# A change to a kernel

A Trainium2 kernel in Tile. Each change is traced through the code before it is run; then its result is given, and at the end why.

## The inputs

From the reference program:

~~~python
D_MODEL = 1024
BATCH = 1
SEQ = 128
DEPTH = 1
DEC_BATCH = 1
DEC_SEQ = 1024
PAST_LEN = 128
GRID_W = 64
N_DIR = 2
RWKV_HEADS = 8
RWKV_HEAD_DIM = 64
RWKV_WIDTH = RWKV_HEADS * RWKV_HEAD_DIM
DECAY_LORA = 64
ICLR_LORA = 64
GATE_LORA = 128
MLSTM_HEADS = 4
MLSTM_HEAD_DIM = 128
MLSTM_WIDTH = MLSTM_HEADS * MLSTM_HEAD_DIM
MLSTM_CHUNK = 64
D_FF = 2816
RMS_EPS = 1e-6
RWKV_GN_EPS = 64e-5
MLSTM_GN_EPS = 1e-5
DECAY_SCALE = 0.606531
RWKV_COLS = 3 * RWKV_WIDTH + N_DIR * DECAY_LORA + N_DIR * ICLR_LORA + GATE_LORA
MLSTM_COLS = 4 * MLSTM_WIDTH + 2 * N_DIR * MLSTM_HEADS
GATE_COLS = 2 * D_MODEL
IN_COLS = RWKV_COLS + MLSTM_COLS + GATE_COLS
kernel_name = 'bidir_rwkv7_mlstm_prefix_dit_step'
_first_inputs = setup_inputs
_narrow_inputs = setup_inputs
~~~

The reference program's inputs, by name, type and shape:

~~~text
x_prompt: float32 [1, 128, 1024]
x_sample: float32 [1, 1024, 1024]
c: float32 [1, 1024]
state_rwkv: float32 [1, 1, 2, 8, 64, 64]
state_mlstm_C: float32 [1, 1, 2, 4, 128, 128]
state_mlstm_n: float32 [1, 1, 2, 4, 128]
state_mlstm_m: float32 [1, 1, 2, 4]
c_ctx: float32 [1024]
ada_w: float32 [1, 1024, 6144]
ada_b: float32 [1, 6144]
norm_g: float32 [1, 4, 1024]
w_in: float32 [1, 1024, 6032]
rwkv_mu: float32 [1, 1920]
rwkv_w0: float32 [1, 2, 512]
rwkv_w_up: float32 [1, 2, 64, 512]
rwkv_a0: float32 [1, 2, 512]
rwkv_a_up: float32 [1, 2, 64, 512]
rwkv_g_up: float32 [1, 128, 512]
rwkv_kk_scale: float32 [1, 512]
rwkv_k_a: float32 [1, 512]
rwkv_r_k: float32 [1, 8, 64]
rwkv_lnx_g: float32 [1, 512]
rwkv_lnx_b: float32 [1, 512]
mlstm_conv: float32 [1, 3, 3, 1024]
mlstm_gate_b: float32 [1, 2, 2, 4]
mlstm_gn_g: float32 [1, 512]
w_branch_rwkv: float32 [1, 512, 1024]
w_branch_mlstm: float32 [1, 512, 1024]
w_out: float32 [1, 1024, 1024]
ffn_up: float32 [1, 1024, 5632]
ffn_conv: float32 [1, 3, 3, 2816]
ffn_conv_b: float32 [1, 2816]
ffn_down: float32 [1, 2816, 1024]
~~~

## The kernel

This version passes the check below. Parts that the changes do not touch are left out, as marked.

~~~python
from contextlib import ExitStack
import numpy as np
import concourse.bass as bass
import concourse.tile as tile
from concourse import mybir
F32 = mybir.dt.float32
F32R = mybir.dt.float32r
AF = mybir.ActivationFunctionType
ALU = mybir.AluOpType
PSUM = bass.MemoryType.PSUM
DRAM = bass.MemoryType.DRAM
T = 1152
NB = 9
G3 = 384
D = 1024
LC = 64
# ... lines 17 to 30 left out
        for j in (-1, 0, 1):
            if i == 0 and j == 0:
                continue
            wt = w(3 * (i + 1) + j + 1)
            r0, r1 = max(0, -i), min(16, 16 - i)
            c0, c1 = max(0, -j), min(64, 64 - j)
            o = out[:, r0:r1, c0:c1]
            v.scalar_tensor_tensor(o, img[:, r0 + i:r1 + i, c0 + j:c1 + j], wt, o, op0=ALU.mult, op1=ALU.add)
            if i == 0:
                o = acc[:, max(0, -j):128 - max(0, j)]
                v.scalar_tensor_tensor(o, raw[:, max(0, j):128 - max(0, -j)], wt, o, op0=ALU.mult, op1=ALU.add)
def tile_kernel(tc, A, O, dbg=None, stop=None):
    with ExitStack() as ctx:
# ... lines 44 to 54 stand in the diff
            return dbg[name]
# ... lines 56 to 70 stand in the diff
    pst = [ExitStack()]
    def banks(**kw):
        pst[0].close()
        pst[0] = ExitStack()
        for nm, n in kw.items():
            rings[nm] = pst[0].enter_context(tc.tile_pool(name=nm, bufs=n, space=PSUM))
    def psg(shape, name="pg"):
        return rings["pg"].tile(shape, F32, tag="pg", name=name)
    def pss(shape, name="ps"):
        return rings["ps"].tile(shape, F32, tag="ps", name=name)
    def psf(shape, name="pf"):
        return rings["pf"].tile(shape, F32, tag="pf", name=name)
    ctx.callback(lambda: pst[0].close())
    banks(pg=3, ps=5)
    def xrows(b):
        return A["x_prompt"][0] if b == 0 else A["x_sample"][0][128 * (b - 1):128 * b]
# ... lines 87 to 92 left out
    bond = dram("bond", [4, 128, T])
    sgdd = dram("sgdd", [128, T])
    yrd = dram("yrd", [4, 128, T])
    qkd = dram("qkd", [NB, 128, 8, 128])
    vmd = dram("vmd", [NB, 128, 4, 128])
    sod = dram("sod", [NB, 128, 4, 128])
    gtd = dram("gtd", [16, T])
    red = dram("red", [2, 36, 2])
    mpd = dram("mpd", [2, 4, NB])
# ... lines 102 to 105 left out
    x1d = dram("x1d", [NB, 128, D])
    wp = pool("wp", 2)
    zsc = ExitStack()
    zst = [pool("zst", 3, zsc)]
    st0 = ExitStack()
    awp = pool("awp", 3, st0)
    xp = pool("xin", 1, st0)
    crp = pool("crp", 1, st0)
    cr = crp.tile([128, 8, 2], F32, name="cr")
    dma(cr[:, :, 0], A["c_ctx"].rearrange("(p k) -> p k", k=8))
    dma(cr[:, :, 1], A["c"][0].rearrange("(p k) -> p k", k=8))
    xts = []
    def load_x(b):
        xt = xp.tile([128, D], F32, name="xt", tag="xt", bufs=NB)
        dma(xt, xrows(b))
        xts.append(xt)
    ident = cst.tile([128, 128], F32, name="ident")
    gp.memset(ident, 0.0)
    gp.affine_select(ident, ident, pattern=[[-1, 128]], compare_op=ALU.not_equal, fill=1.0, base=0,
                     channel_multiplier=1)
    sel = cst.tile([128, 2], F32, name="sel")
    gp.memset(sel, 0.0)
    for j in range(4):
        gp.affine_select(sel, sel, pattern=[[-1, 2]], compare_op=ALU.not_equal, fill=1.0, base=-32 * j,
                         channel_multiplier=1)
    eps6 = cst.tile([128, 1], F32, name="eps6")
    gp.memset(eps6, 1e-6)
    mhalf = cst.tile([128, 8], F32, name="mhalf")
    gp.memset(mhalf, -0.5)
    par = cst.tile([128, 512], F32, name="par")
    off = {}
    prow = pool("prow", 1, st0)
    def load_params(b0, b1, dma_, row):
        rows = {b: row[:, 128 * (b - b0):128 * (b - b0) + 128] for b in range(b0, b1)}
        gp.memset(row[:, 0:128 * (b1 - b0)], 0.0)
        pos = 0
        for item in PARAM_ROWS:
            if item is None:
# ... lines 144 to 146 left out
            ap = A[nm]
# ... lines 148 to 159 left out
        for b in range(b0, b1):
            pt = psg([128, 128], "ptpar")
            pe.transpose(pt, rows[b], ident)
            v.tensor_copy(par[:, 128 * b:128 * b + 128], pt)
    load_params(0, 1, pdma, prow.tile([128, 128], F32, name="prow"))
# ... lines 165 to 168 left out
    gp.memset(ones, 1.0)
    blk = cst.tile([128, 128], F32, name="blk")
    gp.memset(blk, 0.0)
    gp.memset(blk[0:64, 0:64], 1.0)
    gp.memset(blk[64:128, 64:128], 1.0)
    msk = cst.tile([128, 2, 128], F32, name="msk")
    gp.memset(msk, 1.0)
    for h in range(2):
        r = slice(64 * h, 64 * h + 64)
        for d in range(2):
            for inc in range(2):
                sgn = 1 if d == 0 else -1
                gp.affine_select(msk[r, d, 64 * inc:64 * inc + 64], msk[r, d, 64 * inc:64 * inc + 64],
                                 pattern=[[sgn, 64]], compare_op=ALU.is_ge, fill=0.0,
# ... lines 183 to 188 left out
    wa = A["ada_w"][0].rearrange("(p k) n -> p k n", k=8)
    def mod_cols(c0, n, na, aw_, rowpool, ps_):
        rows = []
        for c in range(c0, c0 + n, 512):
# ... lines 193 to 203 left out
            rows.append(row)
        nb = n // 128
        pt = ps_([128, nb, 2], "pmt")
# ... lines 207 to 209 left out
        v.tensor_tensor(modT[:, b0:b0 + nb, :], pt,
                        P("ada_b", b0, nb).unsqueeze(2).to_broadcast([128, nb, 2]), op=ALU.add)
    def ng(i):
        return P("norm_g", 8 * i, 8).unsqueeze(2).to_broadcast([128, 8, 2])
# ... lines 214 to 219 left out
    wa2 = A["ada_w"][0][:, 0:2 * D].rearrange("(p k) (a n) -> p k a n", k=8, a=2)
    def mods1(f):
        aw = awp.tile([128, 8, 2, 128], F32, name="aw")
        dma(aw, wa2[:, :, :, 128 * f:128 * f + 128])
        pm = pss([128, 256], "pmod")
# ... lines 225 to 231 left out
    def mods1b(f, row):
        pt = pss([128, 2, 2], "pmt")
        for j in range(2):
            pe.matmul(pt[:, j, :], row[:, 128 * j:128 * j + 128], sel, start=True, stop=True)
        v.tensor_tensor(modT[:, f:f + 9:8, :], pt, par[:, off["ada_b"] + f:off["ada_b"] + f + 9:8].unsqueeze(2)
                        .to_broadcast([128, 2, 2]), op=ALU.add)
        v.scalar_tensor_tensor(sc1[:, f, :], modT[:, 8 + f, :], 1.0, P("norm_g", f).to_broadcast([128, 2]),
                               op0=ALU.add, op1=ALU.mult)
    def rstd_of(src, dst, eps, n):
        s.activation(dst, src, AF.Sqrt, bias=eps[:src.shape[0]], scale=1.0 / n)
        v.reciprocal(dst, dst)
    ssx = crp.tile([128, NB], F32, name="ssx")
    def norm_x(g):
        g3 = slice(3 * g, 3 * g + 3)
        for b in range(3 * g, 3 * g + 3):
            sq = xp.tile([128, D], F32, name="sq", tag="sq", bufs=2)
            if g == 1:
                v.scalar_tensor_tensor(sq, xts[b], 1.0, xts[b], op0=ALU.mult, op1=ALU.mult,
                                       accum_out=ssx[:, b:b + 1])
# ... lines 251 to 255 left out
    def mod_x(g, fs=range(8)):
        for f in fs:
# ... lines 258 to 263 left out
            for a, b, c in ((0, 1, 0), (1, 3, 1)) if g == 0 else ((0, 3, 1),):
# ... lines 265 to 267 left out
                else:
                    s.activation(hf[:, a:b], pt[:, a:b], AF.Identity, scale=sc1[:, f, c:c + 1],
                                 bias=sh1[:, f, c:c + 1])
# ... lines 271 to 305 left out
        pt = (ps_ or psg)([128, G3])
# ... lines 307 to 363 left out
        for (w2, _), pt in zip(first, pts):
# ... lines 365 to 367 left out
    for (_, ev), pt in zip(first, pts):
# ... lines 369 to 408 left out
    def solve(r, d, e, spare=None):
# ... lines 410 to 416 left out
        X = Xf.rearrange("n (i c) -> n i c", c=32)
# ... lines 418 to 445 left out
    def zm_o(f):
        so = stage()
# ... lines 448 to 451 left out
    def zm_v(f):
# ... lines 453 to 457 left out
        for q in range(3):
            pt = pss([128, 3, 128], "ptvm")
            for j in range(3):
                b = 3 * q + j
                pe.transpose(pt[:, j, :], vf[:, 128 * b:128 * b + 128], ident)
            s.activation(vs[:, G3 * q:G3 * q + G3], pt.rearrange("p a b -> p (a b)"), AF.Copy)
        adma(vmd[:, :, f, :].rearrange("b p t -> p b t"), vs.rearrange("p (b t) -> p b t", t=128))
    def zm_qk(f):
# ... lines 466 to 473 left out
        adma(qkd[:, :, f, :].rearrange("b p t -> p b t"), acc.rearrange("p (b t) -> p b t", t=128))
    def wl_pos(d, g):
        if d == 0:
            return [(slice(6 * g, 6 * g + 6), slice(0, 6), None)]
        if g == 0:
            return [(slice(0, 2), slice(0, 2), -1), (slice(14, 18), slice(2, 6), -1)]
        return [(slice(14 - 6 * g + 0, 20 - 6 * g), slice(0, 6), -1)]
    FILL = [[(zm_o, 0), (zm_qk, 0), (zm_gates, 0), (zm_qk, 1)],
# ... lines 482 to 485 left out
    for p in range(4):
        pc = slice(128 * p, 128 * p + 128)
        wraw = stage()[:, 0:512]
        wup = [pp.tile([128, 4, 128], F32R, name=f"wup{i}", tag=f"wup{i}") for i in range(2)]
        for i, nm in enumerate(("rwkv_w_up", "rwkv_a_up")):
            for h in range(2):
                dma(wraw[64 * h:64 * h + 64, 256 * i:256 * i + 256].rearrange("r (d c) -> r d c", d=2),
                    A[nm][0][:, :, pc].rearrange("d r c -> r d c"))
# ... lines 494 to 503 left out
        sq = pp.tile([128, T], F32, name="sqk", tag="zmisc")
        s.activation(sq, kt, AF.Square, scale=P("rwkv_kk_scale", p))
        for g in range(3):
            gs = slice(G3 * g, G3 * g + G3)
            pt = pss([128, G3], "ptss")
            pe.matmul(pt, blk, sq[:, gs], start=True, stop=True)
# ... lines 510 to 515 left out
        for d in range(2):
# ... lines 517 to 519 left out
            for g in range(3):
                gs = slice(G3 * g, G3 * g + G3)
                pt = pss([128, G3], "ptw")
                for i in range(2):
                    pe.matmul(pt, wup[i][:, d], twd[d][:, gs], start=(i == 0), stop=(i == 1))
                s.activation(cs_[:, gs], pt, AF.Sigmoid, bias=P("rwkv_w0", 4 * d + p))
                pt = pss([128, G3], "pta")
                for i in range(2):
                    pe.matmul(pt, wup[i][:, 2 + d], zad[d][:, gs], start=(i == 0), stop=(i == 1))
                s.activation(at_[:, gs], pt, AF.Sigmoid, bias=P("rwkv_a0", 4 * d + p))
            for g in range(3):
                gs = slice(G3 * g, G3 * g + G3)
                cg = slice(6 * g, 6 * g + 6)
# ... lines 533 to 545 left out
                for n, c, st in wl_pos(d, g):
                    v.tensor_copy(WL[:, n, d, p:p + 1] if st is None else WL[:, n, d, p:p + 1][:, ::st],
# ... lines 548 to 567 left out
                pt = pss([128, 6, LC], "ptA")
                for c in range(6):
                    for h in range(2):
                        hr = slice(64 * h, 64 * h + 64)
                        pe.matmul(pt[hr, c, :], BK[hr, c, 0, :], KR[hr, c, 0, :], start=True, stop=True)
# ... lines 573 to 580 left out
            elif p > 0:
                solve(p - 1, d, gp)
            if d == 0:
                fill = iter(FILL[p])
                fn, f = next(fill)
                fn(f)
        vst = pp.tile([128, NB, 128], F32, name="vst", tag="zmisc")
        for q in range(3):
            pt = pss([128, 3, 128], "ptv")
            for j in range(3):
                b = 3 * q + j
                pe.transpose(pt[:, j, :], vt[:, 128 * b:128 * b + 128], ident)
            s.activation(vst[:, 3 * q:3 * q + 3, :], pt, AF.Copy)
        for h in range(2):
            adma(Vd[h, :, p].rearrange("(b t) c -> t b c", t=128), vst[:, :, 64 * h:64 * h + 64])
        v.scalar_tensor_tensor(kds, rt, P("rwkv_r_k", p), kds, op0=ALU.mult, op1=ALU.mult)
        for g in range(3):
            gs = slice(G3 * g, G3 * g + G3)
            pt = pss([128, G3], "ptbn")
            pe.matmul(pt, blk, kds[:, gs], start=True, stop=True)
            v.tensor_tensor(vt[:, gs], pt, vt[:, gs], op=ALU.mult)
        dma(bond[p], vt)
        for fn, f in fill:
            fn(f)
    stp.close()
    if stop in ("prep", "sol"):
        return
    def zg_groups(fs):
# ... lines 609 to 611 left out
        for i, f in enumerate(fs):
# ... lines 613 to 615 left out
            for g in range(3):
# ... lines 617 to 624 left out
                s.activation(sg[:, G3 * g:G3 * g + G3], pt, AF.Tanh, scale=0.5)
                if g == 2:
                    adma(sgz[f], sg)
                yield
    def fill(n):
        for _ in range(n):
            next(zq, None)
    banks(pg=2, ps=3, pf=3)
    zsc.close()
    zst[0] = pool("zst2", 2, zsc)
    mpc = ExitStack()
    yhp = pool("yh", 1, mpc)
    ysum = yhp.tile([128, NCH, 4, 64], F32, name="ysum", tag="yh")
# ... lines 638 to 646 stand in the diff
        for i in range(2):
# ... lines 648 to 654 stand in the diff
    def new_suv(n):
        suv = cp.tile([128, 2, 2, 2, 4, LC], F32, name="suv", tag="suv", bufs=2)
        for d in range(2):
            c = ORDER[n][d]
            for h in range(2):
                r = slice(64, 128) if h == 0 else slice(0, 64)
                src = Vd[h, c * LC:c * LC + LC].rearrange("t p n -> t (p n)")
# ... lines 662 to 681 stand in the diff
        c = ORDER[n][d]
        q = Front()
        q.KA = cp.tile([128, 4, 2, 128], F32, name="KA", tag="KA", bufs=4)
        for h in range(2):
            hr = slice(64 * h, 64 * h + 64)
            dma(q.KA[hr, :, h, :], KRd[d, c, :, hr].rearrange("p k n -> k p n"))
        q.BK = cp.tile([128, 4, 128], F32, name="BKs", tag="BKs")
        dma(q.BK, BKd[d, c].rearrange("p k n -> k p n"))
        q.TT = TTs[d][n % 2]
        q.AB = ABs[d][n % 2]
        q.XN = cp.tile([128, 4, 32], F32, name="XN", tag="XN", bufs=4)
        xt = Xtd[d].rearrange("(p c h b) (s t) -> p c h b s t", c=NCH, h=2, b=2, s=32)
        xn = Xnd[d].rearrange("(p c h b) (s t) -> p c h b s t", c=NCH, h=2, b=2, s=32)
        f0 = 32 * d
        for h in range(2):
# ... lines 697 to 699 left out
            pdma(q.XN[64 * h + f0:64 * h + f0 + 32], xn[:, c, h, d].rearrange("p s t -> s p t"))
        return q
    def scores(n, d, q):
        f0 = 32 * d
        f1 = 32 - f0
        sc_ = [psf([128, 4, 128], f"psc{h}") for h in range(2)]
        for p, h, hr in HP:
            pe.matmul(sc_[h][:, p, :], q.BK[hr, p, :], q.KA[hr, p, h, :], start=True, stop=True)
        pt = psf([128, 4, 128], "pbk")
        for p in range(4):
            pe.transpose(pt[:, p, :], q.BK[:, p, :], ident)
        q.A0 = cp.tile([128, 4, 32], F32, name="A0", tag="A0")
        for h in range(2):
            hr = slice(64 * h, 64 * h + 64)
            orr = slice(64 - 64 * h, 128 - 64 * h)
            a0 = 64 * h + f0
            s.activation(q.A0[a0:a0 + 32], sc_[h][a0:a0 + 32, :, f1:f1 + 32], AF.Copy)
            v.tensor_tensor(q.KA[orr, :, h, :], sc_[h][orr], msk[orr, d:d + 1, :].to_broadcast([64, 4, 128]),
                            op=ALU.mult)
            v.tensor_tensor(q.AB[hr, :, h, :], sc_[h][hr, :, 64:128],
                            msk[hr, d:d + 1, 64:128].to_broadcast([64, 4, 64]), op=ALU.mult)
        q.BT = cp.tile([128, 4, 128], F32, name="BT", tag="BT", bufs=3)
        s.activation(q.BT, pt, AF.Copy)
    def merge(qs):
        HT = cp.tile([128, 4, 32], F32, name="HT", tag="HT")
        pt = psf([128, 4, 32], "pmh")
# ... lines 726 to 732 left out
        pt = psf([128, 4, 32], "pmt")
# ... lines 734 to 745 left out
    def back(n, qs, suv, suv_next, parts):
        pt = pss([128, 2, 4, LC], "pP")
        for d, q in enumerate(qs):
            for p, h, hr in HP:
                pe.matmul(pt[hr, d, p, :], q.KA[:, p, h, 0:64], suv[:, d, h, 0, p, :], start=True, stop=True)
        Pm = cp.tile([128, 2, 4, LC], F32, name="Pm", tag="Pm", bufs=1)
        s.activation(Pm, pt, AF.Copy, scale=-1.0)
        next(parts)
        pt = pss([128, 2, 4, LC], "pU")
        for d, q in enumerate(qs):
            for p, h, hr in HP:
                pe.matmul(pt[hr, d, p, :], q.TT[:, p, h, :], Pm[:, d, p, :], start=True, stop=True)
        v.tensor_copy(suv[0:64, :, 0, 1], pt[0:64])
        s.activation(suv[64:128, :, 1, 1], pt[64:128], AF.Copy)
        next(parts)
        pn = pss([128, 2, 4, LC], "pN")
        for d, q in enumerate(qs):
            for p, h, hr in HP:
                pe.matmul(pn[hr, d, p, :], q.BT[:, p, 64 * h:64 * h + 64], suv[:, d, h, 1, p, :],
                          start=True, stop=True)
        sn = cp.tile([128, 2, 4, LC], F32, name="sn", tag="sn2", bufs=1)
        for h in range(2):
            hr = slice(64 * h, 64 * h + 64)
            v.tensor_tensor(sn[hr], pn[hr], suv[hr, :, h, 0], op=ALU.add)
            wl = WL[hr, n].unsqueeze(3).to_broadcast([64, 2, 4, LC])
            v.tensor_tensor(sn[hr] if suv_next is None else suv_next[hr, :, h, 0], sn[hr], wl, op=ALU.mult)
        py = pss([128, 2, 4, LC], "pY")
        for d, q in enumerate(qs):
            for p, h, hr in HP:
                pe.matmul(py[hr, d, p, :], q.KA[:, p, h, 64:128], suv[:, d, h, 0, p, :], start=True, stop=False)
                pe.matmul(py[hr, d, p, :], q.AB[:, p, h, :], suv[:, d, h, 1, p, :], start=False, stop=True)
        for d in range(2):
            c = ORDER[n][d]
            if c not in seen:
                s.activation(ysum[:, c], py[:, d], AF.Copy)
                seen.add(c)
            else:
                v.tensor_tensor(ysum[:, c], py[:, d], ysum[:, c], op=ALU.add)
# ... lines 784 to 796 stand in the diff
        bs = slice(128 * b, 128 * b + 128)
# ... lines 798 to 817 stand in the diff
                for h in range(2):
                    hr = slice(64 * h, 64 * h + 64)
                    pe.matmul(pt[hr, p, 64 * c:64 * c + 64], y[hr, 4 * c + p, :], ident[hr, hr],
                              start=True, stop=True)
        yt = rp.tile([128, 4, 128], F32, name="yt", tag="yt")
        for p in range(4):
            s.activation(yt[:, p, :], pt[:, p, :], AF.Identity, scale=P("rwkv_lnx_g", p), bias=P("rwkv_lnx_b", p))
        gp.tensor_tensor(yt, yt, bon, op=ALU.add)
        pgg = psf([128, 4, 128], "pgg")
# ... lines 827 to 835 stand in the diff
        gp.memset(gi, 0.0)
        gp.memset(gf, 0.0)
        for d in range(2):
            for t_, o in ((gi, 0), (gf, 8)):
                dma(t_[64 * d:64 * d + 36], gtd[o + 4 * d:o + 4 * d + 4].rearrange("h (c t) -> (h c) t", t=128))
        yield
        bb = mg.tile([128, 128], F32, name="bb")
        v.scalar_tensor_tensor(bb, gf, -1.0, gf, op0=ALU.mult, op1=ALU.max)
        s.activation(bb, bb, AF.Exp, scale=-1.0)
        s.activation(bb, bb, AF.Ln, bias=ones[:, 0:1])
        lf = gf
        v.scalar_tensor_tensor(lf, gf, 0.0, bb, op0=ALU.min, op1=ALU.subtract)
        gg = gi
        GG = mg.tile([128, 128], F32, name="GG")
        bG = mg.tile([128, 2], F32, name="bG")
        for d in range(2):
            r = slice(64 * d, 64 * d + 64)
# ... lines 853 to 862 left out
        for d in range(2):
            rr = mg.tile([4, NB, 2], F32, name=f"rr{d}")
            dma(rr, red[d].rearrange("(h c) x -> h c x", c=NB))
            rrs.append(rr)
            m0 = mg.tile([4, 1], F32, name=f"m0{d}")
            dma(m0, A["state_mlstm_m"][0, 0, d].unsqueeze(1))
            m0s.append(m0)
        yield
        for d, (rr, m0) in enumerate(zip(rrs, m0s)):
            mm = mg.tile([4, NB + 2], F32, name=f"mm{d}")
            mpv = mg.tile([4, NB], F32, name=f"mpv{d}")
            v.tensor_scalar(mm[:, 0:1], rr[:, 0, 1:2], 0.0, rr[:, 0, 0:1], op0=ALU.max, op1=ALU.add)
            dma(O["s_m"][0, 0, d].unsqueeze(1), mm[:, 0:1])
            gp.memset(mpv[:, 0:1], 0.0)
# ... lines 877 to 885 left out
        mc = mg.tile([128, 1], F32, name="mc")
        gp.memset(mc, 0.0)
        for d in range(2):
            dma(mc[64 * d:64 * d + 36], mpd[d].rearrange("h c -> (h c)").unsqueeze(1))
        yield
        mx = mg.tile([128, 1], F32, name="mx")
# ... lines 892 to 898 left out
        mcs = mg.tile([128, 1], F32, name="mcs")
        v.tensor_scalar(mcs, mc, LSC, None, op0=ALU.add)
        it = lf
        s.activation(it, Ms, AF.Exp, scale=-1.0, bias=mcs)
        dc = mg.tile([128, 1], F32, name="dc")
        v.tensor_tensor(dc, mc, mx, op=ALU.subtract)
        s.activation(dc, dc, AF.Exp)
        for d in range(2):
            r = slice(64 * d, 64 * d + 36)
            dma(Mrd[0, d], Ms[r])
            dma(Mrd[1, d], it[r])
            dma(dcd[d].unsqueeze(1), dc[r])
        yield
        for i, (t_, o) in enumerate(zip((gg, em, gg), gT)):
            pt = psf([128, 128], "pgt")
            pe.transpose(pt, t_, ident)
            if i == 0:
                v.tensor_scalar(o, pt, LSC, None, op0=ALU.add)
                v.tensor_scalar(gg, gg, mx, None, op0=ALU.subtract)
                s.activation(gg, gg, AF.Exp)
            else:
                v.tensor_copy(o, pt)
        dma(decb, dcd.rearrange("d r -> (d r)").unsqueeze(0).to_broadcast([128, 72]))
        yield
# ... lines 923 to 977 stand in the diff
    mp = pool("ms", 2, mpc)
    mf = pool("mf", 2, mpc)
    mbig = mf.tile([128, 2, 128], F32, name="mbig", bufs=1)
    gp.memset(mbig, 0.0)
    for d in range(2):
        sgn = 1 if d == 0 else -1
        gp.affine_select(mbig[:, d], mbig[:, d], pattern=[[sgn, 128]], compare_op=ALU.is_ge, fill=BIG,
                         base=0, channel_multiplier=-sgn)
    if stop == "yr":
# ... lines 987 to 994 stand in the diff
        return t_[:, 64 * d:64 * d + 36].rearrange("p (h c) -> p h c", c=NB)[:, :, c]
    class Chunk:
        pass
    def mload(d, c):
        q = Chunk()
        q.d, q.c = d, c
        q.qk = mp.tile([128, 8, 128], F32, name="qk", tag="qk", bufs=3)
        dma(q.qk, qkd[c])
        q.MI = mp.tile([128, 2, 4, 128], F32, name="MI", tag="MI", bufs=4)
        for x in range(2):
            src = Mrd[x, d].rearrange("(h c) t -> h c t", c=NB)[:, c, :]
            dma(q.MI[:, x], src.unsqueeze(0).to_broadcast([128, 4, 128]))
        return q
# ... lines 1008 to 1014 stand in the diff
        for h in range(4):
            s.activation(dm[:, h, :], dm[:, h, :], AF.Exp, scale=-1.0, bias=cols(gT[0], d, c)[:, h:h + 1])
        if c not in Ss:
            pp_ = psf([128, 4, 128], "pmP")
            for h in range(4):
                pe.matmul(pp_[:, h, :], q.qk[:, 4 + h, :], q.qk[:, h, :], start=True, stop=True)
            Ss[c] = mp.tile([128, 4, 128], F32, name="S", tag="S", bufs=8)
            s.activation(Ss[c], pp_, AF.Copy)
        pk = psf([128, 4, 128], "pmk")
        for h in range(4):
            pe.transpose(pk[:, h, :], q.qk[:, 4 + h, :], ident)
        q.kw = mp.tile([128, 4, 128], F32, name="kw", tag="kw", bufs=2)
# ... lines 1027 to 1029 left out
        gp.tensor_tensor(qi, q.qk[:, 0:4, :], qi, op=ALU.mult)
    def mback(q, CN):
        d, c = q.d, q.c
        CN2 = mp.tile([128, 4, 130], F32, name="CN", tag=f"CN{d}")
        gp.tensor_tensor(CN2[:, :, 0:129], CN[:, :, 0:129],
                         decb[:, 36 * d:36 * d + 36].rearrange("p (h c) -> p h c", c=NB)[:, :, c]
                         .unsqueeze(2).to_broadcast([128, 4, 129]), op=ALU.mult)
        pn = pair("pmN")
        for h in range(4):
            o = pn[:, h // 2, h % 2, 0:129]
            pe.matmul(o, q.MI[:, 0, h, :], q.vx[:, h, 0:129], start=True, stop=False)
            pe.matmul(o, q.MI[:, 1, h, :], CN[:, h, 0:129], start=False, stop=True)
        pc = pair("pmC")
        for h in range(4):
            pe.matmul(pc[:, h // 2, h % 2, 0:129], q.kw[:, h, :], q.vx[:, h, 0:129], start=True, stop=True)
        den = mp.tile([128, 2, 2], F32, name="den", tag="den")
        dn = pn[:, :, :, 128]
# ... lines 1047 to 1067 stand in the diff
        sq = mf.tile([128, 4, 128], F32, name="sqm", tag="sqm")
        va = mf.tile([128, 4], F32, name="va", tag="va")
        for h in range(4):
            s.activation(sq[:, h, :], h3[:, h, :], AF.Square, bias=mu[:, h:h + 1], accum_out=va[:, h:h + 1])
        v.tensor_scalar(va, va, 1.0 / 128, 1e-5, op0=ALU.mult, op1=ALU.add)
        gp.tensor_tensor(va, va, mhalf[:, 0:4], op=ALU.pow)
        for h in range(4):
            v.tensor_scalar(h3[:, h, :], h3[:, h, :], mu[:, h:h + 1], va[:, h:h + 1], op0=ALU.add, op1=ALU.mult)
        so = mf.tile([128, 4, 128], F32, name="som", tag="sqm")
        dma(so, sod[c])
        yield
        pt = psf([128, 4, 128], "pmf")
        for h in range(4):
            pe.transpose(pt[:, h, :], h3[:, h, :], ident)
        for h in range(4):
            v.scalar_tensor_tensor(so[:, h, :], pt[:, h, :], P("mlstm_gn_g", h), so[:, h, :],
# ... lines 1084 to 1134 stand in the diff
        del fins[0:1]
        for m in half:
            next(m)
        if i + 2 < len(SEQ):
            mfront(qs[i + 2])
        fill(1)
# ... lines 1141 to 1154 stand in the diff
        mpc.close()
        return
    mpc.close()
    zsc.close()
    zst[0] = pool("zst3", 3, zsc)
    with tc.tile_pool(name="br", bufs=1) as bp, tc.tile_pool(name="brl", bufs=2) as bl:
        ys = [bp.tile([128, 2, 4, T], F32R, name="y2" + nm) for nm in "mr"][::-1]
        def load_y(y2, src, dma_):
            for k in range(4):
                yt = stage()
                dma_(yt, src[k])
                s.activation(y2[:, 0, k], yt, AF.Copy)
                v.tensor_tensor(y2[:, 1, k], yt, y2[:, 0, k].bitcast(F32), op=ALU.subtract)
        load_y(ys[0], yrd, pdma)
        fill(80)
        load_y(ys[1], ymd, dma)
        banks(pg=5, ps=3)
        wb = (A["w_branch_rwkv"][0], A["w_branch_mlstm"][0])
        for f in range(8):
            w2 = split_w([kp(w[:, 128 * f:128 * f + 128]) for w in wb], 8, 128)
            mod_cols(128 * (16 + 3 * f), 384, 128,
                     lambda: stage()[:, 0:D].rearrange("p (k n) -> p k n", k=8), bl, pss)
            sgs = []
            for i in range(2):
                t_ = bl.tile([128, T], F32, name=f"sg{i}", tag="sg", bufs=3)
                dma(t_, sgz[8 * i + f])
                sgs.append(t_)
            for g in range(3):
                gs = slice(G3 * g, G3 * g + G3)
# ... lines 1184 to 1188 left out
                gp.tensor_tensor(m, m, sgs[1][:, gs], op=ALU.add)
# ... lines 1190 to 1192 left out
    zsc.close()
# ... lines 1194 to 1201 left out
    def modulate(pool, xh, b, scale, shift, AS):
        g, o = divmod(b, 3)
        c = 0 if b == 0 else 1
        for q in range(2):
            pt = pss([128, 4, 128], "ptx")
            for j in range(4):
                f = 4 * q + j
                pe.transpose(pt[:, j, :], xh[:, 128 * f:128 * f + 128], ident)
            hf = pool.tile([128, 4, 128], F32, name="hf", tag="hf")
            for j in range(4):
                f = 4 * q + j
                if b == NB - 1 and j % 2:
                    s.activation(hf[:, j, :], pt[:, j, :], AF.Identity, scale=scale[:, f, c:c + 1],
                                 bias=shift[:, f, c:c + 1])
# ... lines 1216 to 1221 left out
            (v if b == NB - 1 else gp).tensor_tensor(lo, hf, hi.bitcast(F32), op=ALU.subtract)
    def bcast_rows(row, pool, src):
        rows = []
        for c in range(2):
            dst = row(c)
            dg = pool.tile([128, 2, 4, 128], F32, name="dg", tag="wlo", bufs=4)
            for q in range(2):
                pt = psg([128, 4, 128], "pbc")
                v.tensor_tensor(dg[:, q], ident.unsqueeze(1).to_broadcast([128, 4, 128]),
                                src[:, 4 * q:4 * q + 4, c:c + 1].to_broadcast([128, 4, 128]), op=ALU.mult)
                pe.matmul(pt, ones, dg[:, q], start=True, stop=True)
                v.tensor_copy(dst[:, 512 * q:512 * q + 512], pt.rearrange("p a b -> p (a b)"))
            rows.append(dst)
        return rows
    with tc.tile_pool(name="wo", bufs=1) as wop, tc.tile_pool(name="wot", bufs=2) as wt:
        gr = None
        wo2 = [split_w([A["w_out"][0][128 * k:128 * k + 128].unsqueeze(1)], 1, D, wop, f"wo{k}", 1) for k in range(8)]
# ... lines 1239 to 1247 left out
        for blocks in ((0, 1),) + tuple((b,) for b in range(2, NB)):
            pts = {b: [psg([128, 512], "pwo") for q in range(2)] for b in blocks}
            wo_mm(pts, blocks)
            if gr is None:
                gr = bcast_rows(lambda c: wop.tile([128, D], F32, name=f"grow{c}"), wp, g1)
            for b in blocks:
# ... lines 1254 to 1258 left out
                for q in range(2):
                    pt = pts[b][q]
                    s.activation(ob[:, 512 * q:512 * q + 512], pt, AF.Square, accum_out=ss[:, q:q + 1])
# ... lines 1262 to 1268 left out
                s.activation(ob, xt, AF.Square, accum_out=s2)
# ... lines 1270 to 1278 left out
    up, down = A["ffn_up"][0], A["ffn_down"][0]
    NG = 2
    with tc.tile_pool(name="fa", bufs=1) as fa:
        acc = fa.tile([128, NB, D], F32, name="facc")
        with tc.tile_pool(name="ff", bufs=NG + 1) as fp, tc.tile_pool(name="fc", bufs=1) as fc, \
                tc.tile_pool(name="wd", bufs=NG + 1) as wdp:
            uas = {}
            def up_act(i):
                raw = fc.tile([128, T], F32, name="uraw", tag="uraw")
                ua = fc.tile([128, T], F32, name="ua", tag="ua")
                def evac(g, pt):
                    gs = slice(G3 * g, G3 * g + G3)
                    s.activation(raw[:, gs], pt, AF.Copy)
                    s.activation(ua[:, gs], pt, AF.Identity, scale=P("ffn_conv", 22 * 4 + i),
                                 bias=P("ffn_conv_b", i))
# ... lines 1294 to 1297 left out
            def up_val(i):
                ua = uas.pop(i)
                f2 = fp.tile([128, 2, T], F32R, name="f2", tag="f2")
                def evac(g, pt):
                    gs = slice(G3 * g, G3 * g + G3)
# ... lines 1303 to 1307 left out
            def out_norm(b):
                sq = fc.tile([128, D], F32, name="sq3", tag="uraw")
                ss = fa.tile([128, 2], F32, name="ss3", tag="ss3", bufs=3)
                for q in range(2):
                    qs = slice(512 * q, 512 * q + 512)
                    s.activation(sq[:, qs], acc[:, b, qs], AF.Square, accum_out=ss[:, q:q + 1])
                v.tensor_scalar(ss[:, 0:1], ss[:, 0:1], 1.0 / D, 1e-6, op0=ALU.mult, op1=ALU.add)
                s.activation(ss[:, 1:2], ss[:, 1:2], AF.Sqrt, bias=ss[:, 0:1], scale=1.0 / D)
                v.reciprocal(ss[:, 1:2], ss[:, 1:2])
                return ss[:, 1:2]
            def out_sum(b, rs):
                x, y = x3[b // 3][:, b % 3, :], x3[b // 3][:, 3 + b % 3, :]
                out = O["y_prompt"][0] if b == 0 else O["y_sample"][0][128 * (b - 1):128 * b]
                for q in range(2):
                    qs = slice(512 * q, 512 * q + 512)
                    v.scalar_tensor_tensor(x[:, qs], y[:, qs], rs, x[:, qs], op0=ALU.mult, op1=ALU.add)
                    if b == NB - 1:
                        dma(out[:, qs], x[:, qs])
                if b < NB - 1:
# ... lines 1327 to 1329 left out
            for g0 in range(0, NFB, NG):
                fs, wds = [], []
                for i in range(g0, g0 + NG):
                    fs.append(up_val(i))
                    wds.append(split_w([down[128 * i:128 * i + 128].unsqueeze(1)], 1, D, wdp, "wd", NG + 1))
# ... lines 1335 to 1347 left out
                for b in range(NB):
                    bs = slice(128 * b, 128 * b + 128)
# ... lines 1350 to 1371 left out
_OUTS = [("y_prompt", (1, 128, 1024)), ("y_sample", (1, 1024, 1024)), ("s_rwkv", (1, 1, 2, 8, 64, 64)),
         ("s_C", (1, 1, 2, 4, 128, 128)), ("s_n", (1, 1, 2, 4, 128)), ("s_m", (1, 1, 2, 4))]
def kernel(**inputs):
# ... lines 1375 to 1377 left out
    arrays, A = {}, {}
    for name in _INS:
        a = np.ascontiguousarray(inputs[name])
        arrays[f"in_{name}"] = a
        A[name] = nc.dram_tensor(f"in_{name}", a.shape, mybir.dt.from_np(a.dtype), kind="ExternalInput").ap()
    O = {n: nc.dram_tensor(n, sh, F32, kind="ExternalOutput").ap() for n, sh in _OUTS}
# ... lines 1384 to 1387 left out
~~~

## The check

Each version is built for the chip and then run in the instruction-level simulator with its race detector on. The run must end, and the outputs must be finite and agree with the reference within bounds. A version can fail by a data race, a semaphore race, a deadlock, NaN or inf, wrong values, a read of memory that it has not written, or a refusal by the build. The simulator fills memory that was never written with NaN and refuses most reads of bytes that still belong to an earlier tile. Tile gives a tile its slot at its first write; tiles of one tag take their slots in the order in which the code first writes them, while other ready work may be reordered; a deadlock over slots is found when the kernel is built.

## Change 1, to the kernel above

~~~diff
--- before.py
+++ after.py
@@ -44,11 +44,23 @@
         _body(tc, ctx, A, O, dbg or {}, stop)
 def _body(tc, ctx, A, O, dbg, stop):
     nc = tc.nc
-    v, s, gp = nc.vector, nc.scalar, nc.gpsimd
-    dma = nc.sync.dma_start
-    pdma = nc.gpsimd.dma_start
-    adma = nc.scalar.dma_start
-    wdma = nc.scalar.dma_start
+    class Ordered:
+        def __init__(self, eng):
+            self.eng, self.on = eng, False
+        def __getattr__(self, name):
+            f = getattr(self.eng, name)
+            def call(*a, **k):
+                i = f(*a, **k)
+                return tc.keep_in_program_order(i) if self.on else i
+            return call
+    v, s, gp, pe, sy = (Ordered(e) for e in (nc.vector, nc.scalar, nc.gpsimd, nc.tensor, nc.sync))
+    dma, pdma, adma, wdma = sy.dma_start, gp.dma_start, s.dma_start, s.dma_start
+    def pinned(it):
+        for e in (v, s, gp, sy):
+            e.on = True
+        next(it)
+        for e in (v, s, gp, sy):
+            e.on = False
     dpool = ctx.enter_context(tc.tile_pool(name="dram", bufs=1, space=DRAM))
     def dram(name, shape):
         if name in dbg:
@@ -56,15 +68,6 @@
         return dpool.tile(list(shape), F32, name=name)
     def pool(name, bufs, stack=None):
         return (stack or ctx).enter_context(tc.tile_pool(name=name, bufs=bufs))
-    class Ordered:
-        on = False
-        def matmul(self, *a, **k):
-            return self.keep(nc.tensor.matmul(*a, **k))
-        def transpose(self, *a, **k):
-            return self.keep(nc.tensor.transpose(*a, **k))
-        def keep(self, i):
-            return tc.keep_in_program_order(i) if self.on else i
-    pe = Ordered()
     cst = pool("cst", 1)
     actp = pool("actp", 1)
     rings = {}
@@ -638,9 +641,9 @@
     mk = pool("mk", 1, mpc)
     gT = [mk.tile([128, 128], F32, name=f"gT{i}") for i in range(3)]
     decb = mk.tile([128, 72], F32, name="decb")
-    rpc = ExitStack()
-    rp = pool("rpost", 1, rpc)
-    ysp = pool("ysp", 1, rpc)
+    rp = pool("rpost", 1, mpc)
+    cpc = ExitStack()
+    ysp = pool("ysp", 1, cpc)
     TTs = [[ysp.tile([128, 4, 2, LC], F32, name=f"TT{d}{i}") for i in range(2)] for d in range(2)]
     ABs = [[ysp.tile([128, 4, 2, LC], F32, name=f"AB{d}{i}") for i in range(2)] for d in range(2)]
     for d in range(2):
@@ -648,7 +651,7 @@
             v.memset(TTs[d][i], 0.0)
             for h in range(2):
                 gp.memset(ABs[d][i][64 - 64 * h:128 - 64 * h, :, h, :], 0.0)
-    cp = pool("scan", 2, rpc)
+    cp = pool("scan", 2, cpc)
     seen = set()
     ORDER = [(0, 1), (1, 0)] + [(2 + i, 17 - i) for i in range(16)]
     HP = [(p, h, slice(64 * h, 64 * h + 64)) for p in range(4) for h in range(2)]
@@ -662,20 +665,23 @@
                 pdma(suv[r, d, h].rearrange("t x p n -> t x (p n)"),
                      src.unsqueeze(1).to_broadcast([64, 2, 4 * LC]))
         return suv
-    def init_state(latent, suv):
-        if not latent:
+    def state_load():
+        st = rp.tile([128, 2, 4, 64], F32, name="st0", tag="yt")
+        for d in range(2):
+            dma(st[:, d], A["state_rwkv"][0, 0, d].rearrange("(p h) i j -> (h i) p j", h=2))
+        return st
+    def init_state(st, suv):
+        if st is None:
             for h in range(2):
                 gp.memset(suv[64 * h:64 * h + 64, :, h, 0], 0.0)
             return
+        pt = pss([128, 2, 4, 64], "pst")
         for d in range(2):
-            st = cp.tile([128, 4, 64], F32, name="st0", tag="sn2", bufs=1)
-            dma(st, A["state_rwkv"][0, 0, d].rearrange("(p h) i j -> (h i) p j", h=2))
-            pt = pss([128, 4, 64], "pst")
             for p, h, hr in HP:
-                pe.matmul(pt[hr, p, :], st[hr, p, :], ident[hr, hr], start=True, stop=True)
-            for h in range(2):
-                hr = slice(64 * h, 64 * h + 64)
-                v.tensor_copy(suv[hr, d, h, 0], pt[hr])
+                pe.matmul(pt[hr, d, p, :], st[hr, d, p, :], ident[hr, hr], start=True, stop=True)
+        for h in range(2):
+            hr = slice(64 * h, 64 * h + 64)
+            v.tensor_copy(suv[hr, :, h, 0], pt[hr])
     class Front:
         pass
     def loads(n, d):
@@ -784,13 +790,14 @@
         next(parts)
         return sn
     def finish_ctx(sn):
+        pt = pss([128, 2, 4, 64], "pfs")
         for d in range(2):
-            pt = pss([128, 4, 64], "pfs")
             for p, h, hr in HP:
-                pe.matmul(pt[hr, p, :], sn[hr, d, p, :], ident[hr, hr], start=True, stop=True)
-            so = cp.tile([128, 4, 64], F32, name="so", tag="sn2", bufs=1)
-            v.tensor_copy(so, pt)
-            dma(O["s_rwkv"][0, 0, d].rearrange("(p h) i j -> (h i) p j", h=2), so)
+                pe.matmul(pt[hr, d, p, :], sn[hr, d, p, :], ident[hr, hr], start=True, stop=True)
+        so = rp.tile([128, 2, 4, 64], F32, name="so", tag="yt")
+        v.tensor_copy(so, pt)
+        for d in range(2):
+            dma(O["s_rwkv"][0, 0, d].rearrange("(p h) i j -> (h i) p j", h=2), so[:, d])
     gup = rp.tile([128, 512], F32, name="gup", bufs=1)
     dma(gup, A["rwkv_g_up"][0])
     def rpost(b):
@@ -798,20 +805,20 @@
         y = ysum[:, 2 * b:2 * b + 2].rearrange("t c p n -> t (c p) n")
         sgd = rp.tile([128, 128], F32, name="sgd2", tag="sgd2", bufs=2)
         dma(sgd, sgdd[:, bs])
-        bon = rp.tile([128, 4, 128], F32, name="bon", tag="bon")
-        dma(bon, bond[:, :, bs].rearrange("p c t -> c p t"))
         mu = rp.tile([128, 8], F32, name="ymu", tag="ymu", bufs=2)
         v.tensor_reduce(mu, y, axis=mybir.AxisListType.X, op=ALU.add)
         v.tensor_scalar(mu, mu, -1.0 / 64, None, op0=ALU.mult)
-        sq = rp.tile([128, 64], F32, name="sqy", tag="sqy")
+        v.tensor_tensor(y, y, mu.unsqueeze(2).to_broadcast([128, 8, 64]), op=ALU.add)
+        sq = rp.tile([128, 8, 64], F32, name="sqy", tag="bon")
+        s.activation(sq, y, AF.Square)
         va = rp.tile([128, 8], F32, name="yva", tag="yva", bufs=2)
-        for i in range(8):
-            s.activation(sq, y[:, i], AF.Square, bias=mu[:, i:i + 1], accum_out=va[:, i:i + 1])
+        v.tensor_reduce(va, sq, axis=mybir.AxisListType.X, op=ALU.add)
         v.tensor_scalar(va, va, 1.0 / 64, 64e-5, op0=ALU.mult, op1=ALU.add)
         gp.tensor_tensor(va, va, mhalf, op=ALU.pow)
-        for i in range(8):
-            v.tensor_scalar(y[:, i], y[:, i], mu[:, i:i + 1], va[:, i:i + 1], op0=ALU.add, op1=ALU.mult)
+        v.tensor_tensor(y, y, va.unsqueeze(2).to_broadcast([128, 8, 64]), op=ALU.mult)
         yield
+        bon = rp.tile([128, 4, 128], F32, name="bon", tag="bon")
+        pdma(bon, bond[:, :, bs].rearrange("p c t -> c p t"))
         pt = psf([128, 4, 128], "pgt")
         for c in range(2):
             for p in range(4):
@@ -827,9 +834,9 @@
         for p in range(4):
             pe.matmul(pgg[:, p, :], gup[:, 128 * p:128 * p + 128], sgd, start=True, stop=True)
         v.tensor_tensor(yt, pgg, yt, op=ALU.mult)
-        dma(yrd[:, :, bs].rearrange("p c t -> c p t"), yt)
+        pdma(yrd[:, :, bs].rearrange("p c t -> c p t"), yt)
         yield
-    mg = pool("mg", 1, rpc)
+    mg = pool("mg", 1, cpc)
     def gates():
         gi = mg.tile([128, 128], F32, name="gi")
         gf = mg.tile([128, 128], F32, name="gf")
@@ -923,55 +930,51 @@
     def between(n):
         if n + 1 == len(ORDER):
             for i in range(3):
-                if i == 1 and posts:
-                    next(posts.pop())
+                if due:
+                    due.pop(0)()
                 fill(2)
                 yield
             return
         qs = fr[n + 1]
         for d in range(2):
             scores(n + 1, d, qs[d])
-            if d == 1 and posts:
-                next(posts.pop())
             yield
         m = merge(qs)
         next(m)
+        if due:
+            due.pop(0)()
         fill(2)
         next(m)
         yield
     POST = {1: 0, 11: 4, 12: 5, 13: 3, 14: 6, 15: 2, 16: 7}
     zq = zg_groups(list(range(NZ0, 16)))
+    st0 = state_load()
     fr = {n: [loads(n, d) for d in range(2)] for n in range(2)}
     for d in range(2):
         scores(0, d, fr[0][d])
     for _ in merge(fr[0]):
         pass
     suv = new_suv(0)
-    init_state(False, suv)
-    gate = gates()
-    posts = []
+    init_state(None, suv)
+    gate, due = gates(), []
     pe.on = True
     for n in range(len(ORDER)):
-        nxt = None if n in (1, len(ORDER) - 1) else new_suv(n + 1)
+        nxt = None if n + 1 == len(ORDER) else new_suv(n + 1)
+        if n == 1:
+            init_state(st0, nxt)
         if n > 0 and n + 1 < len(ORDER):
             fr[n + 1] = [loads(n + 1, d) for d in range(2)]
-        sn = back(n, fr.pop(n), suv, nxt, between(n))
+        sn = back(n, fr.pop(n), suv, None if n == 1 else nxt, between(n))
+        suv = nxt
         if n == 1:
-            finish_ctx(sn)
-            nxt = new_suv(n + 1)
-            init_state(True, nxt)
-        suv = nxt
+            due.append(lambda sn=sn: finish_ctx(sn))
+        if n in POST:
+            r = rpost(POST[n])
+            next(r)
+            due.append(lambda r=r: next(r))
         if 2 < n < 9:
-            next(gate)
-        if n in POST:
-            posts.append(rpost(POST[n]))
-            next(posts[-1])
-    for b in (1, 8):
-        r = rpost(b)
-        next(r)
-        fill(2)
-        next(r)
-    rpc.close()
+            pinned(gate)
+    cpc.close()
     if stop == "scan":
         mpc.close()
         return
@@ -987,8 +990,15 @@
         mpc.close()
         return
     banks(pg=2, ps=2, pf=2)
-    hsum = yhp.tile([128, NB, 4, 128], F32, name="hsum", tag="yh")
+    h0 = mp.tile([128, 4, 128], F32, name="h0", tag="h0", bufs=1)
+    hsum = []
     seen, Ss = set(), {}
+    def hs_of(c):
+        if c == 0:
+            return h0
+        if not hsum:
+            hsum.append(yhp.tile([128, NB - 1, 4, 128], F32, name="hsum", tag="yh"))
+        return hsum[0][:, c - 1]
     def pair(name):
         return pss([128, 2, 512], name)[:, :, 0:260].rearrange("p q (j n) -> p q j n", n=130)
     def cols(t_, d, c):
@@ -1008,7 +1018,7 @@
     def mfront(q):
         d, c = q.d, q.c
         dm, qi = q.MI[:, 0], q.MI[:, 1]
-        q.vx = mp.tile([128, 4, 130], F32, name="vx", tag="vx", bufs=3)
+        q.vx = mp.tile([128, 4, 130], F32, name="vx", tag="vx", bufs=2)
         dma(q.vx[:, :, 0:128], vmd[c])
         gp.memset(q.vx[:, :, 128:129], 1.0)
         gp.tensor_tensor(dm, dm, mbig[:, d:d + 1, :].to_broadcast([128, 4, 128]), op=ALU.add)
@@ -1047,21 +1057,22 @@
         v.tensor_tensor(den, dn, cols(gT[1], d, c).rearrange("p (q j) -> p q j", j=2), op=ALU.max)
         v.scalar_tensor_tensor(den, dn, -1.0, den, op0=ALU.mult, op1=ALU.max)
         v.reciprocal(den, den)
-        hs = hsum[:, c].rearrange("p (q j) n -> p q j n", j=2)
+        hs = hs_of(c).rearrange("p (q j) n -> p q j n", j=2)
         if c not in seen:
             for h in range(4):
                 s.activation(hs[:, h // 2, h % 2, :], pn[:, h // 2, h % 2, 0:128], AF.Copy,
                              scale=den[:, h // 2, h % 2:h % 2 + 1])
             seen.add(c)
         else:
-            ht = mp.tile([128, 2, 2, 128], F32, name="ht", tag="ht", bufs=1)
-            v.tensor_tensor(ht, pn[:, :, :, 0:128], den.unsqueeze(3).to_broadcast([128, 2, 2, 128]), op=ALU.mult)
-            gp.tensor_tensor(hs, hs, ht, op=ALU.add)
+            for h in range(4):
+                o = hs[:, h // 2, h % 2, :]
+                v.scalar_tensor_tensor(o, pn[:, h // 2, h % 2, 0:128], den[:, h // 2, h % 2:h % 2 + 1], o,
+                                       op0=ALU.mult, op1=ALU.add)
         C4 = CN2.rearrange("p (q j) n -> p q j n", j=2)[:, :, :, 0:129]
         v.tensor_tensor(C4, pc[:, :, :, 0:129], C4, op=ALU.add)
         return CN2
     def mfinish(c):
-        h3 = hsum[:, c]
+        h3 = hs_of(c)
         mu = mf.tile([128, 4], F32, name="mu", tag="mu")
         v.tensor_reduce(mu, h3, axis=mybir.AxisListType.X, op=ALU.add)
         v.tensor_scalar(mu, mu, -1.0 / 128, None, op0=ALU.mult)
@@ -1084,51 +1095,57 @@
                                    op0=ALU.mult, op1=ALU.mult)
         dma(ymd[:, :, 128 * c:128 * c + 128].rearrange("h p t -> p h t"), so)
         yield
-    def state(latent):
-        CNs = []
-        for d in range(2):
-            CN = mp.tile([128, 4, 130], F32, name="CN", tag=f"CN{d}")
-            if not latent:
-                gp.memset(CN, 0.0)
-            else:
-                cn = mf.tile([128, 4, 128], F32, name="cn0", tag="sqm")
-                dma(cn, A["state_mlstm_C"][0, 0, d].rearrange("h v k -> v h k"))
-                nr = mf.tile([4, 128], F32, name="nr0", tag="nr0")
-                dma(nr, A["state_mlstm_n"][0, 0, d])
-                pt = psf([128, 4, 128], "pmi")
-                for h in range(4):
-                    pe.transpose(pt[:, h, :], cn[:, h, :], ident)
-                v.tensor_copy(CN[:, :, 0:128], pt)
-                pt = psf([128, 4], "pmi2")
-                pe.transpose(pt, nr, ident[0:4, 0:4])
-                v.tensor_copy(CN[:, :, 128], pt)
-            CNs.append(CN)
-        return CNs
-    def states_out(CNs):
-        for d in range(2):
-            pt = psf([128, 4, 128], "pmo")
-            for h in range(4):
-                pe.transpose(pt[:, h, :], CNs[d][:, h, 0:128], ident)
-            co = mf.tile([128, 4, 128], F32, name="co", tag="sqm")
-            v.tensor_copy(co, pt)
-            dma(O["s_C"][0, 0, d].rearrange("h v k -> v h k"), co)
-            pt = psf([4, 128], "pmo2")
-            pe.transpose(pt, CNs[d][:, :, 128], ident)
-            no = mf.tile([4, 128], F32, name="no", tag="nr0")
-            v.tensor_copy(no, pt)
-            dma(O["s_n"][0, 0, d], no)
+    def state(d, cn=None, nr=None):
+        CN = mp.tile([128, 4, 130], F32, name="CN", tag=f"CN{d}")
+        if cn is None:
+            gp.memset(CN, 0.0)
+            return CN
+        pt = psf([128, 4, 128], "pmi")
+        for h in range(4):
+            pe.transpose(pt[:, h, :], cn[:, h, :], ident)
+        v.tensor_copy(CN[:, :, 0:128], pt)
+        pt = psf([128, 4], "pmi2")
+        pe.transpose(pt, nr, ident[0:4, 0:4])
+        v.tensor_copy(CN[:, :, 128], pt)
+        return CN
+    def state_loads(d):
+        cn = mf.tile([128, 4, 128], F32, name="cn0", tag="sqm")
+        dma(cn, A["state_mlstm_C"][0, 0, d].rearrange("h v k -> v h k"))
+        nr = mf.tile([4, 128], F32, name="nr0", tag="nr0")
+        dma(nr, A["state_mlstm_n"][0, 0, d])
+        return cn, nr
+    def state_out(d, CN):
+        pt = psf([128, 4, 128], "pmo")
+        for h in range(4):
+            pe.transpose(pt[:, h, :], CN[:, h, 0:128], ident)
+        co = mf.tile([128, 4, 128], F32, name="co", tag="sqm")
+        v.tensor_copy(co, pt)
+        dma(O["s_C"][0, 0, d].rearrange("h v k -> v h k"), co)
+        pt = psf([4, 128], "pmo2")
+        pe.transpose(pt, CN[:, :, 128], ident)
+        no = mf.tile([4, 128], F32, name="no", tag="nr0")
+        v.tensor_copy(no, pt)
+        dma(O["s_n"][0, 0, d], no)
     MORD = [(0, 0)] + [(1 + i, 8 - i) for i in range(8)]
     SEQ = [(d, cc[d]) for cc in MORD for d in range(2)]
-    CNs = state(False)
+    CNs = [state(d) for d in range(2)]
     qs = [mload(*dc) for dc in SEQ[0:3]]
+    sts = [state_loads(d) for d in range(2)]
+    rps = [rpost(b) for b in (1, 8)]
+    next(rps[0])
     for q in qs[0:2]:
         mfront(q)
+    next(rps[1])
+    fill(2)
     fins, half = [], []
     for i, (d, c) in enumerate(SEQ):
         if i + 3 < len(SEQ):
             qs.append(mload(*SEQ[i + 3]))
         done = c in seen
         CNs[d] = mback(qs[i], CNs[d])
+        if i < 2:
+            next(rps[i])
+            sts[d] = state(d, *sts[d])
         for m in half:
             next(m)
         half = fins[0:1]
@@ -1141,14 +1158,14 @@
         if done:
             fins.append(mfinish(c))
         if i == 1:
-            states_out(CNs)
-            CNs = state(True)
-            fill(2)
+            for e in range(2):
+                state_out(e, CNs[e])
+            CNs = sts
     for m in half:
         next(m)
     for m in fins:
         next(m)
-        fill(4)
+        fill(2)
         next(m)
     pe.on = False
     if stop == "ym":
~~~

### Trace

1. The hunks in order.
 - `Ordered` now wraps five engines. The DMA names come from wrappers, and `pinned` turns order on for v, s, gp and sy.
 - `rp` moves to `mpc`; `ysp`, `cp` and `mg` go to `cpc`.
 - `st0` and `so` become one [128,2,4,64] tile each, under tag `yt`. `pst` and `pfs` become one tile each.
 - `rpost` centres y in place, `sqy` takes tag `bon`, and two DMAs move to `pdma`.
 - `between` and the scan loop use `due`, and blocks 1 and 8 run in the mLSTM phase.
 - `h0` is split off `hsum` (now NB-1 chunks), `vx` has 2 bufs, and `ht` is gone.
 - `state` and `states_out` are split per direction.

2. Wrapper. `__getattr__` fires only for names missing on the instance, so `eng` and `on` are direct. `call` reads `self.on` when called, so `dma = sy.dma_start`, bound early, still obeys `pinned`. `pe.on` is set as before, and the `keep` method is called only inside the removed class in the printed lines. `st0` rebinds a name that held an ExitStack; no later printed line uses that stack, and its close is in left-out lines.

3. `st0` and `init_state`. The tile is 2*4*64*4 = 2048 bytes, as is `yt`. Both d slices are loaded before the matmuls. `pst` is 2048 bytes a partition, one bank. Each matmul is start and stop at once, so one clearing the bank's bits harms no open group; this is the zero-region rule on the Trainium skill's PSUM page. Halves h=0 and h=1 write different quadrants. `suv[hr, :, h, 0]` is [64,2,4,64], matching `pt[hr]`. The other half of `suv` comes from `new_suv`, so every partition is written.

4. Scan loop. At n=0, `nxt` is suv(1). At n=1, `nxt = new_suv(2)` takes the slot of suv(0), whose last read is in back(0). `back` receives None, so sn(1) itself gets the WL product, and `suv = nxt` carries the loaded state. At n=17, `nxt` is None. A middle trip, n=11, is unchanged apart from `due`.

5. `due` by hand. During back(1) the list is empty; afterwards it holds finish_ctx and rpost(0) part 2. n=2 pops the first and n=3 the second. n=11 to 16 each append one, and n=12 to 17 each pop one; the last is popped in the three-trip branch. Nothing remains at `cpc.close()`.

6. Does deferring `finish_ctx` close a cycle through `sn2`, bufs=1? The third `next(parts)` comes after sn(2) is written in code order, so sn(2) needs sn(1)'s slot while sn(1)'s readers stand later.
 PE is in program order: pP, pU, pN, pY of n=2, then the first part of merge(3), then the pfs matmuls. pY needs KA, AB and suv(2), not sn(2). merge(3) works on scores(3); its inner lines are left out, but its printed inputs are the fronts alone.

7. Ring `ps` for the same place has three slots. pP(2) is freed by Pm, pU(2) by the two copies into suv, and pN(2) stays held by the blocked sn(2). pY takes one freed slot and pfs the other. So pfs can run, sn(1) is released, and sn(2) follows. Vector is not pinned at n=2, because `if 2 < n < 9` starts at 3, so a waiting sn(2) does not hold other ready work. The copy to `so` needs `yt` from st0, whose readers ran at n=1. No cycle.

8. `yt` order is st0, so, yt(0), yt(4) and on, each released before the next needs it. `bon` order in the scan is sq(b), bon(b). In the mLSTM phase it is sq(1), sq(8), bon(1), bon(8); sq(8) needs only the reduce of sq(1), and bon(1) only that of sq(8). `sgd2`, `ymu` and `yva` have bufs=2, enough for two open posts.

9. `rpost` arithmetic. mu is -sum/64; y gains mu; sq is the square; va is sum/64 + eps, to the power -0.5; y is multiplied by it. This equals the old formula. `y` is [128,8,64] and the broadcasts match. `bond` and `yrd` are tiles of `dpool`, so dependencies cover the queue change, including `load_y(ys[0], yrd, pdma)`.

10. `pinned(gate)` runs at n=3 to 8, six calls as before. Even if pinned work kept its place against everything on its engine, does anything before a gate wait for something after? In n=3, scores(4,1) writes the fourth BT against bufs=3 and needs the pN(3) reads of BT(3,0); both precede the gate. sn(3) and suv(4) do too. `gates` itself writes each of its own tiles, and `red`, `mpd` and `dcd`, before reading them. The exact effect of `keep_in_program_order` is not printed.

11. `hsum` against `ysum`, tag `yh`, bufs=1. SEQ is (0,0), (1,0), (0,1), (1,8), so i=0 and 1 use c=0, hence `h0`. rpost part 2 for blocks 1 and 8 runs at i=0 and i=1, the last reads of ysum. `hsum` is first written at i=2. Chunk c maps to c-1, 0 to 7 of 8, in range. Had chunk 0 stayed in `hsum`, mback(0) would have waited on later posts; the split removes that.

12. mLSTM state. Tag CN0, 2 slots: initial A; CN2(i=0) B; the loaded state takes A after mback(0) read it; mback at i=2 takes B after `state_out` at i=1. CN1 is the same one step later. `sqm`: cn0(0) and cn0(1) fill both slots and are read at i=0 and 1; then co(0), co(1), then mfinish, first started at i=2. `nr0` is alike. Column 129 of the loaded CN is unwritten, but every read stops at 129.

13. `vx` with 2 bufs: mfront(2) follows mback(0), the last reader of vx(0). mfront's printed PE work does not read `vx`. The new `scalar_tensor_tensor` has one PSUM tensor, one SBUF tensor and a [P,1] scalar, which the PSUM page's limit of one PSUM tensor input allows. PSUM stays at pg 2 + ps 2x2 + pf 2 = 8 banks; pgt and pgg use both pf slots and then free them without needing a third.

14. Space. The mLSTM phase gains rp, about 7.3 KiB. Its printed tiles: 12288 qk + 16384 MI + 4160 vx + 16384 S + 4096 kw + 8320 CN + 64 den + 2048 h0 + 6272 mf = 70016. The scan phase: 16384 ysp + 16384 suv + 16384 KA + 4096 BKs + 2048 XN + 1024 A0 + 6144 BT + 1024 HT + 2048 Pm + 2048 sn = 67584, plus mg's four 512-byte tiles = 69632, plus mg's small tiles. Both phases carry rp, zst2 and yh. So mLSTM is near or below a scan peak that shrank by `sqy`. Left-out tiles on either side remain a small doubt.

15. Do fewer `fill` calls leave a half-filled `sg` when `zsc.close()` runs? The printed yields give at most 3*16 = 48. The new count is 17*2 + 6 + 2 + 18 = 60 before the tail, which exceeds the printed yields; the left-out lines of `zg_groups` may hold more.

16. No fault was met. The riskiest new access is sn(1), read one step late through the single `sn2` slot; it closes on `pt = pss([128, 2, 4, 64], "pfs")`, whose slot and matmuls need nothing from sn(2). Residual doubt lies in the pinning call and the space of unseen tiles. The forecast is a pass.

Verdict before the run: it passes the check (chance of passing: 82 in 100).

### Result

The version passed the check.

## Why change 1 passed

A near version produced NaN or inf:

~~~text
NonfiniteError: yrd_77 has 16384 nan elements, 11.11111111111111%
~~~

From that version to this one:

~~~diff
--- before.py
+++ after.py
@@ -957,5 +957,5 @@
     suv = new_suv(0)
     init_state(None, suv)
-    gate, posts, due = gates(), [], []
+    gate, due = gates(), []
     pe.on = True
     for n in range(len(ORDER)):
@@ -969,9 +969,8 @@
         if n == 1:
             due.append(lambda sn=sn: finish_ctx(sn))
-        due += [lambda r=r: next(r) for r in posts]
-        posts = []
         if n in POST:
-            posts.append(rpost(POST[n]))
-            next(posts[0])
+            r = rpost(POST[n])
+            next(r)
+            due.append(lambda r=r: next(r))
         if 2 < n < 9:
             pinned(gate)
~~~

The place most easily broken is the end of the `due` list. `rpost(b)` writes its 128 columns of `yrd` only in its second part, and for the blocks in `POST` that part runs only if its callback is popped in a later `back`. `POST` ends at 16, so block 7 has just one later trip, n=17.

`due.append(lambda r=r: next(r))` queues the callback in the same trip as the first `next(r)`. Then `if due:` / `due.pop(0)()` in `between(17)` runs it. Pops at n=12 to 17 match the six appends at n=11 to 16, so no callback is left.

The near version put the generator into `posts` and moved it to `due` one trip later. Block 7 was moved after `back(17)`, where nothing pops any more, so its columns of `yrd` were never written. The other eight blocks were finished.

The message fits: one slice of `yrd` is 128 x 1152 = 147456 elements, and 128 x 128 = 16384 of them is 11.11%, one block of nine. The reader is likely `dma_(yt, src[k])` in `load_y`. The deciding rule comes from the code, that deferred work must be drained before its reader, together with the check's statement that unwritten memory holds NaN.

On a chip. No chip run of this version is shown, and a pass in the simulator leaves that open.

The trace in hindsight. The forecast was right. Step 5 decided it: six appends at n=11 to 16, six pops at n=12 to 17, list empty. Step 14 has a false number: `rp`, "about 7.3 KiB", is 2048 + 1024 + 2048 + 2048 + 128 = 7296 bytes, 7.125 KiB; the conclusion is unaffected. Steps 6 and 10 leaned on left-out merge lines and an unprinted `keep_in_program_order`, and step 14 on left-out tiles. The pass settles these for the simulator and build: no slot deadlock and enough space.

To carry over. When a generator's second part is deferred to a callback list, count appends and pops through the last loop trip: an item queued one trip later can land after the final pop and leave its DRAM block unwritten.
